# A change to a kernel

A Trainium2 kernel in raw Bass. Each change is traced through the code before it is run; then its result is given, and at the end why.

## The inputs

From the reference program:

~~~python
D_MODEL = 1024
BATCH = 1
SEQ = 256
DEPTH = 2
GRID_W = 64
CTX_LEN = 256
N_EVEN = (DEPTH + 1) // 2
N_ODD = DEPTH // 2
EPS = 1e-6
ROPE_HEAD_DIM = 64
ROPE_FREQS = ROPE_HEAD_DIM // 4
ROPE_BASE = 10000.0
SC_WIDTH = D_MODEL // 2
DA_HEADS = 4
DA_HEAD_DIM = ROPE_HEAD_DIM
DA_V_DIM = 2 * DA_HEAD_DIM
DA_QK_WIDTH = DA_HEADS * 2 * DA_HEAD_DIM
DA_WIDTH = DA_HEADS * DA_V_DIM
Q_BLOCK = 128
EVEN_SPLITS = (SC_WIDTH, 2 * SC_WIDTH, 3 * SC_WIDTH, 3 * SC_WIDTH + DA_QK_WIDTH, 3 * SC_WIDTH + 2 * DA_QK_WIDTH)
EVEN_IN = 3 * SC_WIDTH + 2 * DA_QK_WIDTH + DA_WIDTH
EVEN_OUT = SC_WIDTH + DA_WIDTH
POOL_WINDOWS = (2, 4, 8, 16)
POOL_RADII = tuple(w // 2 for w in POOL_WINDOWS)
POOL_GROUPS = 4
POOL_WIDTH = D_MODEL // 2
POOL_GROUP_DIM = POOL_WIDTH // POOL_GROUPS
RET_HEADS = 4
RET_QK_DIM = ROPE_HEAD_DIM
RET_V_DIM = 2 * RET_QK_DIM
RET_QK_WIDTH = RET_HEADS * RET_QK_DIM
RET_WIDTH = RET_HEADS * RET_V_DIM
RET_CHUNK = 128
ODD_OUT = POOL_WIDTH + RET_WIDTH
TOP_K = 4
def setup_inputs(seed=0):
    out = dict(first_inputs(seed))
    for name, value in second_inputs(seed + 1).items():
        if name != "x":
            out[name + "_2"] = value
    return out
def setup_inputs(seed=0):
    import zlib
    import numpy as np
    out = dict(_drawn_inputs(seed))
    spreads = {}
    factors = {'da_q_norm': 5.52,
     'da_k_norm': 4.811,
     'da_lq1': 7.666,
     'da_lk1': 8.0,
     'da_lq2': 6.449,
     'da_lk2': 8.0,
     'da_subln_g': 2.728,
     'pool_scale': 3.641,
     'ret_gn_g': 6.269,
     'ffn_conv_b': 8.0,
     'g_post_mix_2': 2.937,
     'attn_norm_w_2': 2.945,
     'hgrn_lb_2': 3.703,
     'hgrn_norm_w_2': 6.402,
     'g_post_ffn_2': 4.393,
     'b_router_2': 4.231,
     'b_gu_2': 8.0,
     'b_down_2': 8.0}
    for name, (base, spread) in spreads.items():
        noise = np.random.default_rng([zlib.crc32(name.encode()), seed]).standard_normal(out[name].shape)
        drawn = base * np.exp(spread * noise) if base else spread * noise
        out[name] = __import__('jax').numpy.asarray(drawn.astype(out[name].dtype))
    for name, factor in factors.items():
        out[name] = (out[name] * factor).astype(out[name].dtype)
    return out
~~~

## The kernel

This version passes the check below. Parts that the changes do not touch are left out, as marked.

~~~python
from contextlib import ExitStack
import numpy as np
import concourse.bass as bass
from concourse import mybir
ALU = mybir.AluOpType
ACT = mybir.ActivationFunctionType
AX = mybir.AxisListType
F32 = mybir.dt.float32
I32 = mybir.dt.int32
P = 128
D = 1024
DC = D // P
S = 256
# ... lines 14 to 33 left out
TAB = [("ones", 256), ("eps", 1), ("ident", 128), ("bd64", 128), ("rot", 128), ("cos", 256), ("sin", 256),
# ... lines 35 to 46 left out
def tables():
# ... lines 48 to 50 left out
    t["ones"] = np.ones((P, 2 * P))
# ... lines 52 to 82 left out
def program(nc, xin, vec, tab, late, brouter, mod_w, ev_w_in, ev_w_out, od_w_in, od_w_out, pool_w,
            ffn_w_up, ffn_w_down, w_ada, w_in2, w_out2, w_router, w_gu, w_down, out):
    with ExitStack() as ctx:
# ... lines 86 to 90 left out
        xT = sb("xT", [P, DC, T2])
        hT = sb("hT", [P, DC, T2])
# ... lines 93 to 96 left out
        modv = sb("modv", [P, 3, 48, 2])
        gsc = sb("gsc", [P, 6, DC, 2])
# ... lines 99 to 115 left out
        ident, ones, bd64, rotm = C("ident"), C("ones", 0, P), C("bd64"), C("rot")
# ... lines 117 to 134 left out
        def G(name):
            if name not in names:
                names[name] = sem(name)
            return names[name]
# ... lines 139 to 165 left out
        NORM = [(0, 0, T2), (0, 3, T2), (1, 0, T2), (1, 3, S), (2, 0, S), (2, 3, S)]
# ... lines 167 to 196 left out
        ST = [[big[:, 21 + n // 4, P * (n % 4):P * (n % 4) + P] for n in range(8)],
              [hT[:, 4 + n // 2, S + P * (n % 2):S + P * (n % 2) + P] for n in range(8)]]
# ... lines 199 to 221 left out
        SGT = big[:, 12, 0:S]
        SEL = big[:, 12, S:S + 2 * CAP].rearrange("p (t s) -> p t s", t=2)
        SGS = big[:, 23, 0:4 * CAP].rearrange("p (t s) -> p t s", t=2)
        OH = big[:, 23, 4 * CAP:6 * CAP].rearrange("p (l s) -> p l s", l=2)
        BG = tmp[:, 1, :]
        BD = tmp[:, 2, 0:S]
        GT = tmp[:, 4, 0:S]
        posn = big[:, 13, 0:64].rearrange("p (t e) -> p t e", t=2)
        gate = big[:, 13, 64:128].rearrange("p (t e) -> p t e", t=2)
        offt = big[:, 13, 128:128 + MAXB + 1]
        lg = big[:, 13, 192:256].rearrange("p (t e) -> p t e", t=2)
        lr = big[:, 13, 256:320].rearrange("p (t e) -> p t e", t=2)
        msk = big[:, 13, 320:384].rearrange("p (t e) -> p t e", t=2)
        cum = big[:, 13, 384:416]
        rt = big[:, 13, 416:512]
        le = big[:, 14, 0:NE]
        le2 = big[:, 14, NE:2 * NE]
        col = big[:, 14, 2 * NE:2 * NE + 3]
        diag = big[:, 15, 0:2 * (MAXB + 1)]
        LP = GL[:, 0:S]
        pgain = sm[:, 112:120]
        NPAIR = FC
        HSUM = [wring[:, NARROW + i // 2, 1024 * (i % 2):1024 * (i % 2) + 1024].rearrange("p (k s) -> p k s", k=4)
                for i in range(4)]
        WSUM = [wring[:, NARROW + 2 + i, :].rearrange("p (t k n) -> p t k n", t=4, k=4) for i in range(2)]
        PART = [[wring[:, NARROW + 4, 768 * i + S * x:768 * i + S * x + S] for x in range(3)] for i in range(2)]
        COUT = [tmp[:, 4:6, :], big[:, 22:24, :]]
        PRODUCTS = {}
        order = 0
        for i in range(NPAIR + 1):
            for name in (("first", "t4", "t2", "t1", "b21", "t3") if i == 0 else
                         ("first", "b22", "t2", "t1", "b21", "t3", "t4")):
                who = i - 1 if name == "b22" else i
                if 0 <= who < NPAIR:
                    order += 1
                    PRODUCTS[who, name] = order
        def pair_banks(i, half):
            return [bank[4 * (i % 2) + x][:, 0:half] for x in range(4)]
        PAIR_SLOT = {}
        SUMMED = [(0, 5)] + [(1, part) for part in range(5)] + [(2, 1), (2, 2)]
        at_half = [wring[:, NARROW + i // 2, D * (i % 2):D * (i % 2) + D] for i in range(10)]
        MODW = at_half[0:3]
        LATEW, LATE_SUM = [wring[:, 9, 0:D], wring[:, 9, D:], wring[:, 10, 0:D]], [wring[:, 11, 0:D], wring[:, 11, D:]]
        ACC = [at_half[6:8], at_half[3:5], at_half[5:7], at_half[7:8], at_half[8:9], at_half[9:10],
               LATE_SUM[0:1], LATE_SUM[1:2]]
        summed = [0]
        for i in range(8):
            for t in range(8):
                summed.append(summed[-1] + len(ACC[i]))
        def mod_tile(n):
            return (LATEW if n >= 48 else MODW)[n % 3]
# ... lines 273 to 278 stand in the diff
            pending = [0]
            def mm(o, l, r, start, stop, inc=None):
                ins = pe.matmul(o, l, r, start=start, stop=stop, skip_group_check=True)
                if inc is not None:
                    ins.then_inc(inc, 1)
                elif pending[0]:
                    ins.then_inc(w_used, 1)
                    pending[0] -= 1
                return ins
            def claim(key, b=None):
                if b is None:
                    b = ringbank[0] % 4
                    ringbank[0] += 1
                turn[key] = (b, turns[b])
                if turns[b]:
                    pe.wait_ge(bank_free[b], turns[b])
                turns[b] += 1
                return bank[b], bank_full[b]
            def slot(src):
                stream.append(src)
                i, uses = place()
                pe.wait_ge(w_full[i], 16 * (uses + 1))
                return wring[:, i, :]
            def done():
                pending[0] += 1
            def stat(key, mat, srcs, waits):
                bk, fl = claim(key)
                for i, s in enumerate(srcs):
                    waits(i)
                    last = i == len(srcs) - 1
# ... lines 309 to 316 stand in the diff
                    modulation(*IN_NORM[n])
                if n == 1:
                    turn_rows(0, 5)
            seen = [0]
# ... lines 321 to 327 stand in the diff
                for s in range(4):
                    ws = slot((w[:, 2 * s:2 * s + 2, D * part:D * part + D], 2048)).rearrange("p (k n) -> p k n", k=2)
                    for k in range(2):
                        t = 2 * s + k
                        for g in range(4):
                            mm(bk[32 * g:32 * g + 32, 0:256], cs[:, t, :], ws[:, k, 256 * g:256 * g + 256],
                               t == 0, t == 7, fl if t == 7 and g == 3 else None)
                    done()
            def reduce(m, part):
                i = SUMMED.index((m, part))
                ws = ACC[i]
                if i == 0:
                    pe.wait_ge(G("sel_set"), 1)
                pe.wait_ge(G("mod_acc"), summed[8 * i + 8])
                bk, fl = claim(("mr", m, part), 4 + part % 2)
                for x, acc in enumerate(ws):
                    last = x == len(ws) - 1
                    w = 2 if m == 2 else x
                    for g in range(4):
                        mm(bk[32 * g:32 * g + 32, 0:256], sel[:, 32 - w:64 - w], acc[:, 256 * g:256 * g + 256],
                           x == 0, last, fl if last and g == 3 else None)
            def turn_rows(m, part):
                freed(pe, ("mr", m, part))
                bk, fl = claim(("mod", m, part), 6 if m == 0 or (m == 1 and part % 2 == 0) else 7)
                for i in range(2):
                    ins = pe.transpose(bk[:, P * i:P * i + P], rows[:, part % 2, P * i:P * i + P], ident)
                ins.then_inc(fl, 1)
            def project(keys, src, n, T, wait=True, first=0, tok0=0):
                ws = slot(src).rearrange("p (k n) -> p k n", k=8)
                for cc, key in enumerate(keys):
                    bk, fl = claim(key)
                    for k in range(DC):
                        if wait:
                            hwait(n, k)
                        mm(bk[:, 0:T], ws[:, k, P * cc:P * cc + P], hT[:, k, tok0:tok0 + T],
                           k == 0, k == DC - 1, fl if k == DC - 1 else None)
                done()
            def project_rows(tag, w, c0, n, tiles, cols=range(2)):
                for s in cols:
                    ws = slot(colsrc(w, c0 + 256 * s)).rearrange("p (k n) -> p k n", k=8)
                    for tt in tiles:
                        bk, fl = claim((tag, s, tt))
                        for k in range(DC):
                            hwait(n, k)
                            mm(bk[:, 0:256], hT[:, k, P * tt:P * tt + P], ws[:, k, :],
                               k == 0, k == DC - 1, fl if k == DC - 1 else None)
                    done()
            def contract(tag, w, srcs, T, waits, behind=None, between=None):
                ng = (len(srcs) + 7) // 8
                for pair in range(4):
                    b2 = [claim((tag, 2 * pair + cc)) for cc in range(2)]
                    for g in range(ng):
                        k0, k1 = 8 * g, min(8 * g + 8, len(srcs))
                        ws = slot(colsrc(w, 256 * pair, 256, k0, k1)).rearrange("p (k n) -> p k n", n=256)
                        for cc in range(2):
                            for k in range(k0, k1):
# ... lines 384 to 386 left out
                                mm(b2[cc][0][:, 0:T], ws[:, k - k0, P * cc:P * cc + P], srcs[k],
# ... lines 388 to 393 left out
            def ffn_seven(l, T):
                n, half = 1 + 2 * l, T // 2
# ... lines 396 to 404 left out
                def moving(kh, th):
                    return [hT[:, 4 * kh + k, half * th:half * th + half] for k in range(4)]
# ... lines 407 to 476 left out
                contract(("dn", l), ffn_w_down[l], [big[:, j, 0:T] for j in range(FC)], T,
# ... lines 478 to 491 left out
            mm(bk[:, 0:2], ones[0:64, :], sm[0:64, 0:2], True, True, fl)
            win = ev_w_in[0]
            def qk_stat(c):
                freed(pe, ("qk", c))
                stat(("qks", c), bd64, [tmp[:, c % 2, :]], lambda i: None)
# ... lines 497 to 538 left out
            def fill(u, held):
                ws = held.rearrange("p (k n) -> p k n", k=8)
                if u < 4:
                    bk, fl = claim(("v0", 1, u))
                    for k in range(DC):
                        mm(bk[:, 0:256], hT[:, k, P * u:P * u + P], ws[:, k, :], k == 0, k == DC - 1,
                           fl if k == DC - 1 else None)
                else:
                    part, j = FILL[u]
                    bk, fl = claim(("g", part, j))
                    for k in range(DC):
                        mm(bk[:, :], ws[:, k, P * (j % 2):P * (j % 2) + P], hT[:, k, :], k == 0, k == DC - 1,
# ... lines 551 to 566 left out
            for h in range(4):
                stat(("os", h), ones, [hT[:, h, :]], lambda i: pe.wait_ge(G("o_squared"), h + 1))
# ... lines 569 to 615 left out
            for h in range(4):
                stat(("ros", h), ones, [hT[:, h, 0:S]], lambda i: freed(pe, ("ro", h)))
# ... lines 618 to 723 left out
            for c in range(4):
# ... lines 725 to 727 left out
                stat(("as2", c), bd64, [hT[:, c, S:T2]], taken)
# ... lines 729 to 731 left out
            for h in range(4):
                stat(("or2", h), ones, [hT[:, 4 + h, 0:S]], lambda i: freed(pe, ("or", h)))
            contract("wo2", w_out2[0], CAT2, S, lambda k: pe.wait_ge(G("cat2"), k + 1))
            stat("post", ones, [hT[:, c, 0:S] for c in range(DC)], lambda c: freed(pe, ("wo2", c)))
# ... lines 736 to 750 left out
            for k in range(DC):
                s = k % 4
                hwait(5, k)
                mm(bk[NE * s:NE * s + NE, 0:S], wr[:, k, :], hT[:, k, 0:S], k < 4, k >= 4, fl if k == DC - 1 else None)
            freed(pe, "lp")
            for tt in range(2):
                bk, fl = claim(("lg", tt))
                mm(bk[:, 0:NE], LP[:, P * tt:P * tt + P], C("fold4"), True, False)
                mm(bk[:, 0:NE], ones[0:1, :], brow[0:1, :], False, True, fl)
            def turn_h2(tt):
                for g in range(2):
                    bk, fl = claim(("h2", tt, g), 6 + g)
                    for i in range(4):
                        ins = pe.transpose(bk[:, P * i:P * i + P], hT[:, 4 * g + i, P * tt:P * tt + P], ident)
# ... lines 765 to 768 left out
            for tt in range(2):
                bk, fl = claim(("rank", tt))
                mm(bk[:, 0:NE], C("tri"), msk[:, tt, :], True, tt == 0, fl if tt == 0 else None)
                if tt:
                    mm(bk[:, 0:NE], ones, msk[:, 0, :], False, True, fl)
            bk, fl = claim("count")
            for tt in range(2):
                mm(bk[:, 0:NE], ones, msk[:, tt, :], tt == 0, tt == 1, fl if tt else None)
# ... lines 777 to 779 left out
            mm(bk[:, 0:2 * (MAXB + 1)], ones, diag, True, True, fl)
# ... lines 781 to 786 left out
            base = len(stream)
            MOE["slot0"] = base
            for s in range(RING):
                place()
            def wslot(s, e):
                i, uses, last = places[base + s]
# ... lines 793 to 814 left out
            def turn_act(hf):
                for c in (2 * hf, 2 * hf + 1):
# ... lines 817 to 825 left out
            def bias():
                for hf, i in ((0, 0), (1, 1), (0, 1), (1, 0)):
                    rows_of = slice(64 * hf, 64 * hf + 64)
                    xmm(halves(bank[4 + hf], i), OH[rows_of, i, :], BG[rows_of, :], True, False)
# ... lines 830 to 900 left out
                pe.wait_ge(G("m_sgt"), b)
                token_ids(b + 3, G("moe_used"))
                def banks_read():
                    pe.wait_ge(G("m_oh"), b + 2)
                    pe.wait_ge(G("m_lin_in"), b + 1)
                pe.wait_ge(G("m_yk"), b)
                scatter(None, banks_read)
                bias()
                pe.wait_ge(G("m_act"), b + 1)
                turn_act(0)
                pe.wait_ge(G("m_tok"), b + 1)
                turn_act(1)
                down(e, b + 1)
            pe.wait_ge(G("m_xg"), nblk + 1)
            pe.wait_ge(G("m_gs"), nblk)
            flip(bank[7], SGS.rearrange("p t s -> p (t s)"), 2, G("m_gt"))
            pe.wait_ge(G("m_sgt"), nblk)
            pe.wait_ge(G("m_yk"), nblk)
            scatter(G("moe_done"))
            pe.wait_ge(G("m_lin_in"), nblk)
            for n, c in enumerate((0, 1, 2, 3, 6, 7, 4, 5)):
                if c < 6:
                    pe.wait_ge(G("fin_sq_act"), c + 1)
                else:
                    pe.wait_ge(G("fin_sq_dve"), 1)
                mm(bank[4][:, 0:S], ones, hT[:, c, 0:S], n == 0, n == DC - 1, G("fin_stat") if n == DC - 1 else None)
        @block.scalar
        def _(act):
            chain = [0]
            def link(ins):
                chain[0] += 1
                ins.then_inc(G("act_chain"), 1)
                act.wait_ge(G("act_chain"), chain[0])
            def A(o, i, f, **kw):
                return act.activation(o, i, f, **kw)
            def rstd(key, o, n, width):
                bk = full(act, key)
                r = A(o, bk[:, 0:width], ACT.Ln, scale=1.0 / n, bias=C("eps"))
                release(r, key)
                freed(act, key)
                return A(o, o, ACT.Exp, scale=-0.5)
            def logs():
                act.preload_act_table_set("natural_log_exp_and_others")
            def norm_root(n, ready):
                m, part, T = NORM[n]
                if n in (0, 2, 4):
                    logs()
                for c in range(DC):
                    ready(c)
                    A(hT[:, c, 0:T], xT[:, c, 0:T], ACT.Square).then_inc(G("x_squared"), 1)
                rstd(("stat", n), tmp[:, 0, 0:T], D, T).then_inc(G("rstd"), 1)
# ... lines 952 to 963 stand in the diff
                norm_root(n, ready)
                if n == 1:
                    take_rows(0, 5)
                norm_affine(n)
            def ffn_seven(l, T):
                half = T // 2
                for i in range(NPAIR + 1):
                    if i < NPAIR:
                        act.wait_ge(G(f"st_prod{l}"), PRODUCTS[i, "first"])
                        if i >= 2:
                            act.wait_ge(G(f"st_c22{l}"), i - 1)
                        A(PART[i % 2][0][:, 0:half], pair_banks(i, half)[0], ACT.Copy).then_inc(G(f"st_p1{l}"), 1)
                    jj = (i - 1) // 2
                    if i % 2:
                        act.wait_ge(G(f"st_out{l}"), i)
                        act.wait_ge(G(f"st_c11{l}"), i)
                        for c in range(2):
                            j = 2 * jj + c
                            if j >= 4:
                                act.wait_ge(G(f"st_act{l}"), j - 3)
                            A(tmp[:, j % 4, 0:T], COUT[0][:, c, 0:T], ACT.Identity, scale=V1(f"fcw_{l}", FC + j),
                              bias=V1(f"fcb_{l}", j)).then_inc(G(f"ffn_mid{l}"), 1)
                    if i < NPAIR:
                        act.wait_ge(G(f"st_prod{l}"), PRODUCTS[i, "b21"])
                        if i >= 2:
                            if i % 2:
                                act.wait_ge(G(f"st_act{l}"), 2 * jj)
                            else:
                                act.wait_ge(G(f"st_conv{l}"), i // 2)
                        A(COUT[i % 2][:, 0, 0:half], pair_banks(i, half)[0], ACT.Copy).then_inc(G(f"st_c11{l}"), 1)
                    if i % 2:
                        act.wait_ge(G(f"st_conv{l}"), jj + 1)
                        for j in (2 * jj, 2 * jj + 1):
                            A(tmp[:, j % 4, 0:T], tmp[:, j % 4, 0:T], ACT.Silu).then_inc(G(f"ffn_silu{l}"), 1)
            in_rows = {}
            def take_rows(m, part):
                bk = full(act, ("mr", m, part))
                if part % 2 in in_rows:
                    full(act, in_rows[part % 2])
                in_rows[part % 2] = ("mod", m, part)
                release(A(rows[:, part % 2, :], bk[:, 0:256], ACT.Copy), ("mr", m, part))
            act.dma_start(vecs[:, 0:VLATE], vec[:, 0:VLATE]).then_inc(G("vecs_in"), 16)
            act.dma_start(tabs[:, 0:TLATE], tab[:, 0:TLATE]).then_inc(G("tabs_in"), 16)
            act.wait_ge(G("vecs_in"), 16)
            act.wait_ge(G("cs_zero"), 1)
            A(cs[:, :, 0:2], V("cin").rearrange("p (t w) -> p t w", w=2), ACT.Silu)
            A(cs[:, :, 2], V("c2"), ACT.Silu).then_inc(G("cond"), 1)
            act.wait_ge(G("tabs_in"), 16)
            act.wait_ge(G("x_loaded"), 16)
            norm_root(0, lambda c: None)
            take_rows(0, 0)
            take_rows(0, 1)
            norm_affine(0)
# ... lines 1017 to 1037 left out
                release(A(Vt(tt)[:, 256 * s:256 * s + 256], bk[:, 0:256], ACT.Copy), ("v0", s, tt))
            act.dma_start(vecs[:, VLATE:], vec[:, VLATE:]).then_inc(G("late_params"), 16)
            act.dma_start(tabs[:, TLATE:], tab[:, TLATE:]).then_inc(G("late_params"), 16)
            for tt in range(4):
                take_v(0, tt)
            def exps(u):
                h, qt = UNITS[u]
                w = T2 if qt < 2 else S
                act.wait_ge(G("att_max"), u + 1)
                if u >= 2:
                    full(act, ("pt", u - 2))
                for m in range(2):
                    bk = full(act, ("s", u, m))
                    release(A(tmp[:, 2 * (u % 2) + m, 0:w], bk[:, 0:w], ACT.Exp, scale=0.125,
                              bias=sm[:, 8 + 8 * (u % 2) + m:9 + 8 * (u % 2) + m],
                              accum_out=sm[:, 10 + 8 * (u % 2) + m:11 + 8 * (u % 2) + m]), ("s", u, m))
            def copy_pt(u):
                h, qt = UNITS[u]
                w = T2 if qt < 2 else S
                bk = full(act, ("pt", u))
                if u >= 2:
                    full(act, ("o", u - 2))
                release(A(tmp[:, 4 + u % 2, 0:w], bk[:, 0:w], ACT.Copy), ("pt", u))
            def copy_o(u):
                h, qt = UNITS[u]
                bk = full(act, ("o", u))
                release(A(Oh(h)[:, P * qt:P * qt + P], bk[:, 0:P], ACT.Copy), ("o", u))
            def copy_c(j):
                bk = full(act, ("g", 1, j))
                release(A(big[:, 20 + j, :], bk[:, :], ACT.Copy), ("g", 1, j))
            for u in range(len(UNITS) + 2):
                if u < len(UNITS):
                    exps(u)
                if u < 4:
                    take_v(1, u)
                if u in FILL and FILL[u][0] == 1:
                    copy_c(FILL[u][1])
                if 1 <= u <= len(UNITS):
                    copy_pt(u - 1)
                if u >= 2:
                    copy_o(u - 2)
            freed(act, ("o", len(UNITS) - 1))
            full(act, ("g", 0, 3))
            for h in range(4):
                A(hT[:, h, :], Oh(h), ACT.Square).then_inc(G("o_squared"), 1)
            for h in range(4):
                rstd(("os", h), tmp[:, h, :], P, T2).then_inc(G("o_rstd"), 1)
            norm(1, lambda c: freed(act, ("wo0", c)))
            act.wait_ge(G("late_params"), 32)
            ffn_seven(0, T2)
# ... lines 1088 to 1093 stand in the diff
            def decay(h):
                if h:
                    act.wait_ge(G("rd_done"), h)
                else:
                    act.wait_ge(G("dist"), 1)
                A(RD[h], DISTF, ACT.Exp, scale=sm[:, 24 + h:25 + h])
                A(EXPB, DISTB, ACT.Exp, scale=sm[:, 28 + h:29 + h]).then_inc(G("decays"), 1)
            decay(0)
            for i in range(2):
                bk = full(act, ("rk", i))
                release(A(RK[i], bk[:, :], ACT.Copy), ("rk", i))
            decay(1)
            for i in range(2):
                bk = full(act, ("rq", i))
                release(A(RQ[i], bk[:, 0:S], ACT.Copy, scale=0.125), ("rq", i))
            decay(2)
            for s in range(2):
                for tt in range(4):
                    bk = full(act, ("v1", s, tt))
                    release(A(RV[tt][:, 256 * s:256 * s + 256], bk[:, 0:256], ACT.Copy), ("v1", s, tt))
                if s == 0:
                    decay(3)
            for j in range(4):
                bk = full(act, ("rg", j))
                release(A(RG[j], bk[:, 0:S], ACT.Silu), ("rg", j))
            for g in range(4):
                bk = full(act, ("rp", g))
                release(A(RCAT[g], bk[:, 0:S], ACT.Copy), ("rp", g))
            for h in range(4):
                bk = full(act, ("ro", h))
                A(RO[h], bk[:, 0:S], ACT.Copy)
                release(A(hT[:, h, 0:S], bk[:, 0:S], ACT.Square), ("ro", h))
            logs()
            for h in range(4):
                rstd(("ros", h), RS[h], P, S).then_inc(G("ro_rstd"), 1)
            norm(3, lambda c: freed(act, ("wo1", c)))
            ffn_seven(1, S)
            take_rows(2, 1)
            take_rows(2, 2)
            act.wait_ge(G("lb_diff"), 1)
            A(sm[:, 32:36], sm[:, 32:36], ACT.Sigmoid).then_inc(G("lb"), 1)
            norm(4, lambda c: freed(act, (("dn", 1), c)))
            for h in range(4):
                bk = full(act, ("frg", h))
                release(A(KE[h], bk[:, 0:S], ACT.Sigmoid), ("frg", h))
            for h in range(4):
                bk = full(act, ("qr", h))
                release(A(QE[h], bk[:, 0:S], ACT.Silu), ("qr", h))
            for j in range(4):
                bk = full(act, ("grg", j))
# ... lines 1144 to 1178 left out
            def a_take(u):
# ... lines 1180 to 1184 left out
                release(A(a2_heads(hT[:, :, S:T2], u), o, ACT.Square), ("ao", u))
# ... lines 1186 to 1190 left out
            def take_or(h):
                bk = full(act, ("or", h))
                A(OR[h], bk[:, 0:S], ACT.Copy)
                release(A(hT[:, 4 + h, 0:S], bk[:, 0:S], ACT.Square), ("or", h))
# ... lines 1195 to 1229 left out
            for c in range(DC):
                bk = full(act, ("wo2", c))
                A(Y2[c], bk[:, 0:S], ACT.Copy, scale=pgain[:, c:c + 1])
                release(A(hT[:, c, 0:S], bk[:, 0:S], ACT.Square), ("wo2", c))
# ... lines 1234 to 1263 left out
            def take_act(n):
                for hf in range(2):
                    act.wait_ge(G("m_at"), 2 * n + hf - 1)
                    A(AC[:, S * hf:S * hf + S], bank[6 + hf][:, S * hf:S * hf + S], ACT.Copy).then_inc(G("m_ac"), 1)
# ... lines 1268 to 1284 left out
            for c in range(6):
                A(hT[:, c, 0:S], bank[c // 2][:, S * (c % 2):S * (c % 2) + S], ACT.Square).then_inc(G("fin_sq_act"), 1)
# ... lines 1287 to 1290 left out
        def _(dve):
# ... lines 1292 to 1303 left out
            MUL, ADD, SUB = ALU.mult, ALU.add, ALU.subtract
            def modulation(m, part):
# ... lines 1306 to 1308 left out
                mv = modv[:, m, 8 * part:8 * part + 8, :].rearrange("p (g i) w -> p g i w", i=2)
# ... lines 1310 to 1314 left out
                if part % 3 == 1:
                    freed(dve, key)
                    gain = (("n1_0", "n2_0"), ("n1_1", "n2_1"), ("gpm", "gpf"))[m][part // 3]
                    STT(gsc[:, 2 * m + part // 3, :, 0:w], modv[:, m, 8 * part:8 * part + 8, 0:w], 1.0,
                        V(gain).unsqueeze(2).to_broadcast([P, DC, w]), ADD, MUL).then_inc(G("gsc"), 1)
            def norm(n):
                T = NORM[n][2]
                dve.wait_ge(G("rstd"), n + 1)
                for c in range(DC):
                    TT(hT[:, c, 0:T], xT[:, c, 0:T], tmp[:, 0, 0:T], MUL).then_inc(G("x_scaled"), 1)
            def residual(tag, m, part, T):
                for c in range(DC):
                    bk = full(dve, (tag, c))
                    for hf in range(T // S):
                        ins = STT(xT[:, c, S * hf:S * hf + S], bk[:, S * hf:S * hf + S],
                                  modv[:, m, 8 * part + c, hf:hf + 1], xT[:, c, S * hf:S * hf + S], MUL, ADD)
                    release(ins, (tag, c))
            def seg(ap, T):
                return ap[:, 0:T].rearrange("p (g s) -> p g s", s=S)
            def accumulate(m, part, ts=range(8)):
                i = SUMMED.index((m, part))
                for t in ts:
                    n = 8 * i + t
                    dve.wait_ge(G(f"modw_in{n % 3}"), 16 * (n // 3 + 1))
                    for x, acc in enumerate(ACC[i]):
                        w = 2 if m == 2 else x
                        if t:
                            dve.wait_ge(G("mod_acc"), summed[n - 1] + x + 1)
                            ins = STT(acc, mod_tile(n), cs[:, t, w:w + 1], acc, MUL, ADD)
                        else:
                            ins = TS(acc, mod_tile(n), cs[:, t, w:w + 1], None, MUL)
                        ins.then_inc(G("mod_acc"), 1)
            def residual_pair(tag, m, part, pair, T):
                for c in (2 * pair, 2 * pair + 1):
                    bk = full(dve, (tag, c))
                    for hf in range(T // S):
                        ins = STT(xT[:, c, S * hf:S * hf + S], bk[:, S * hf:S * hf + S],
                                  modv[:, m, 8 * part + c, hf:hf + 1], xT[:, c, S * hf:S * hf + S], MUL, ADD)
                    release(ins, (tag, c))
            def weight_sums(l, i):
                at, uses, last = places[PAIR_SLOT[l, i]]
                ws = wring[:, at, :].rearrange("p (k n) -> p k n", k=8)
                b11, b12, b21, b22 = ws[:, 0:4, 0:P], ws[:, 0:4, P:], ws[:, 4:8, 0:P], ws[:, 4:8, P:]
                t1, t2, t3, t4 = (WSUM[i % 2][:, t] for t in range(4))
                dve.wait_ge(w_full[at], 16 * (uses + 1))
                if i >= 2:
                    dve.wait_ge(G(f"st_prod{l}"), PRODUCTS[i - 2, "t4"])
                link(TT(t1, b12, b11, SUB))
                link(TT(t2, b22, t1, SUB))
                TT(t3, b22, b12, SUB)
                TT(t4, t2, b21, SUB).then_inc(G(f"st_wsum{l}"), 1)
            def ffn_seven(l, T):
# ... lines 1367 to 1373 stand in the diff
                    TT(HSUM[2][:, :, 0:half], hT[:, 0:4, 0:half], hT[:, 0:4, half:T], SUB).then_inc(G(f"st_hsum{l}"), 1)
                    dve.wait_ge(G(f"st_hsum{l}"), 1)
                    TT(HSUM[3][:, :, 0:half], hT[:, 4:8, 0:half], HSUM[1][:, :, 0:half], SUB).then_inc(G(f"st_hsum{l}"), 1)
                def u2(i):
                    p1, q2, q3 = [t[:, 0:half] for t in PART[i % 2]]
                    dve.wait_ge(G(f"st_p1{l}"), i + 1)
                    dve.wait_ge(G(f"st_prod{l}"), PRODUCTS[i, "t2"])
                    TT(q2, pair_banks(i, half)[1], p1, ADD).then_inc(G(f"st_u2{l}"), 1)
                def lower(i):
                    x0, x1, y0, y1 = pair_banks(i, half)
                    p1, q2, q3 = [t[:, 0:half] for t in PART[i % 2]]
                    dve.wait_ge(G(f"st_prod{l}"), PRODUCTS[i, "t3"])
                    link(TT(q3, x1, p1, ADD))
                    TT(COUT[i % 2][:, 1, half:T], y0, q3, ADD).then_inc(G(f"st_c22{l}"), 1)
                    dve.wait_ge(G(f"st_prod{l}"), PRODUCTS[i, "t4"])
                    TT(COUT[i % 2][:, 0, half:T], q3, y1, SUB)
                def upper(i):
                    dve.wait_ge(G(f"st_prod{l}"), PRODUCTS[i, "b22"])
                    TT(COUT[i % 2][:, 1, 0:half], pair_banks(i, half)[2], PART[i % 2][1][:, 0:half], ADD).then_inc(G(f"st_out{l}"), 1)
                def convolve(jj):
                    for c in range(2):
                        j = 2 * jj + c
                        t, co = seg(tmp[:, j % 4, :], T), seg(COUT[0][:, c, :], T)
                        dve.wait_ge(G(f"ffn_mid{l}"), j + 1)
                        link(STT(t[:, :, 1:S], co[:, :, 0:S - 1], V1(f"fcw_{l}", j), t[:, :, 1:S], MUL, ADD))
                        ins = STT(t[:, :, 0:S - 1], co[:, :, 1:S], V1(f"fcw_{l}", 2 * FC + j), t[:, :, 0:S - 1], MUL, ADD)
                    ins.then_inc(G(f"st_conv{l}"), 1)
                def gate(jj):
                    dve.wait_ge(G(f"st_out{l}"), 2 * jj + 2)
                    dve.wait_ge(G(f"st_c11{l}"), 2 * jj + 2)
                    for c in range(2):
                        j = 2 * jj + c
                        dve.wait_ge(G(f"ffn_silu{l}"), j + 1)
                        TT(big[:, j, 0:T], tmp[:, j % 4, 0:T], COUT[1][:, c, 0:T], MUL).then_inc(G(f"st_act{l}"), 1)
                if l == 0:
                    full(dve, ("mr", 0, 5))
                hidden_sums()
                if l == 0:
                    modulation(0, 5)
                for i in range(NPAIR):
                    if i + 1 < NPAIR:
                        weight_sums(l, i + 1)
                    if i:
                        upper(i - 1)
                        if i % 2 == 0:
                            gate(i // 2 - 1)
                    u2(i)
                    if i % 2:
                        convolve(i // 2)
                    lower(i)
# ... lines 1424 to 1541 left out
            dve.wait_ge(G("x_scaled"), 3 * DC)
# ... lines 1543 to 1571 left out
            for g, r in enumerate((1, 2, 4, 8)):
                cs_, w_ = tmp[:, 4, 0:S], tmp[:, 4, S:T2]
                freed(dve, ("rp", g))
                link(v.tensor_tensor_scan(cs_, C("ones"), RCAT[g], 0.0, MUL, ADD))
# ... lines 1576 to 1680 left out
            TT(pgain, V("gqm"), modv[:, 2, 16:24, 0], MUL).then_inc(G("pgain"), 1)
# ... lines 1682 to 1728 left out
            link(v.tensor_tensor_scan(cum, C("ones", 0, NE), nb, 0.0, MUL, ADD))
# ... lines 1730 to 1786 left out
                dve.wait_ge(G("m_prod"), n)
                dve.wait_ge(G("m_sig"), n)
                TT(AV, LI, SI, MUL).then_inc(G("m_act"), 1)
            def take_ids(n, held):
                dve.wait_ge(G("m_rows"), n + 1)
                if held is not None:
                    dve.wait_ge(G("m_xn"), held)
                v.tensor_copy(ITOK[0:1, :], bank[7][0:1, 0:CAP]).then_inc(G("m_tok"), 1)
            def take_y(n):
                dve.wait_ge(G("m_y"), n)
                v.tensor_copy(YK, bank[6][:, :]).then_inc(G("m_yk"), 1)
            dve.wait_ge(G("tables"), 2)
            nblk = dve.value_load(itab[0:1, 2, MAXB:MAXB + 1], min_val=NE, max_val=MAXB - 1)
            one_hot(0)
            select(0, 0)
            e1 = dve.value_load(itab[0:1, 0, 1:2], min_val=0, max_val=NE - 1)
            dve.wait_ge(G("m_rows"), 1)
            select(e1, 1)
            take_x(1)
            activate(1, e1)
            e2 = dve.value_load(itab[0:1, 0, 2:3], min_val=0, max_val=NE - 1)
            dve.wait_ge(G("m_rows"), 2)
            select(e2, 2)
            take_x(2)
            take_ids(2, None)
            with dve.Fori(1, nblk) as b:
                ep = dve.value_load(itab[0:1, 0, bass.ds(b - 1, 1)], min_val=0, max_val=NE - 1)
                en = dve.value_load(itab[0:1, 0, bass.ds(b + 1, 1)], min_val=0, max_val=NE - 1)
                es = dve.value_load(itab[0:1, 0, bass.ds(b + 2, 1)], min_val=0, max_val=NE - 1)
                take_y(b)
                gselect(ep, b - 1, b)
                dve.wait_ge(G("m_rows"), b + 2)
                select(es, b + 2)
                activate(b + 1, en)
                take_ids(b + 2, b)
            fgain = sm[:, 112:120]
            TT(fgain, V("gqf"), modv[:, 2, 40:48, 0], MUL)
            el = dve.value_load(itab[0:1, 0, bass.ds(nblk - 1, 1)], min_val=0, max_val=NE - 1)
            gselect(el, nblk - 1, nblk)
            take_y(nblk)
            dve.wait_ge(G("moe_done"), 1)
            link(v.tensor_copy(big[:, 19, :], bank[3][:, :]))
            y = big[:, 19, :].rearrange("p (c s) -> p c s", s=S)
            TT(hT[:, 6:8, 0:S], y, y, MUL).then_inc(G("fin_sq_dve"), 1)
            dve.wait_ge(G("fin_rstd"), 1)
            for c in range(DC):
                ins = STT(YF[c], bank[c // 2][:, S * (c % 2):S * (c % 2) + S], fgain[:, c:c + 1], tmp[:, 0, 0:S], MUL, MUL)
                if c < DC - 1:
                    ins.then_inc(G("y_final"), 1)
                else:
                    link(ins)
# ... lines 1838 to 1843 stand in the diff
            nblk = pool.value_load(itab[0:1, 2, MAXB:MAXB + 1], min_val=NE, max_val=MAXB - 1)
            with pool.Fori(1, nblk) as b:
                pool.wait_ge(G("m_tok"), b)
                pool.wait_ge(G("m_xg"), b + 1)
                pool.tensor_tensor(PACE, IDS[0:1, 0:1], IDS[0:1, 1:2], ALU.add)
                for g in range(CAP // 16):
                    _, toks = nc.values_load_multi_w_load_instructions(
                        ITOK[0:1, 16 * g:16 * g + 16], engines=[pool.engine], min_val=0, max_val=S - 1,
                        skip_runtime_bounds_check_because="each is 0 or the number of one token, below S")
                    for i, t in enumerate(toks):
                        s = 16 * g + i
                        ins = pool.tensor_copy(target[:, :, :, s:s + 1], source[:, :, :, bass.ds(t, 1)])
                ins.then_inc(G("m_xn"), 1)
            for c in range(DC - 1):
                pool.wait_ge(G("y_final"), c + 1)
                pool.tensor_tensor(xT[:, c, 0:S], xT[:, c, 0:S], YF[c], ALU.add).then_inc(G("x_final"), 1)
        @block.sync
        def _(sp):
            sp.dma_start(xT[:, :, :], xin).then_inc(G("x_loaded"), 16)
            n0 = MOE["slot0"]
            def load(n, src, w):
                i = places[n][0]
                sp.dma_start(wring[:, i, 0:w] if len(src.shape) == 2 else
                             wring[:, i, 0:w].rearrange("p (k n) -> p k n", k=src.shape[1]),
                             src).then_inc(w_full[i], 16)
            def wait_free(n):
                i, uses, last = places[n]
                if last >= 0:
                    sp.wait_ge(w_used, min(last + 1, n))
                if last == PAIR_SLOT["back", 0]:
                    for part in range(5):
                        full(sp, ("mr", 1, part))
                if last == PAIR_SLOT["back", 1]:
                    full(sp, ("mr", 2, 1))
                    full(sp, ("mr", 2, 2))
            def load_mod(n):
                m, part = SUMMED[n // 8]
                t = n % 8
                if n == 0:
                    sp.wait_ge(w_used, PAIR_SLOT["free"])
                if n == 8:
                    sp.wait_ge(G("st_prod0"), PRODUCTS[NPAIR - 1, "b22"])
                    sp.wait_ge(G("st_out0"), NPAIR)
                if n == 48:
                    sp.wait_ge(G("st_prod1"), PRODUCTS[NPAIR - 1, "b22"])
                    sp.wait_ge(G("st_out1"), NPAIR)
                if n >= 3:
                    sp.wait_ge(G("mod_acc"), summed[n - 2])
                w = (mod_w[0], mod_w[1], w_ada[0])[m].rearrange("(p t) n -> p t n", t=8)
                sp.dma_start(mod_tile(n), w[:, t, D * part:D * part + D]).then_inc(G(f"modw_in{n % 3}"), 16)
            at = PAIR_SLOT["down", 0] + NARROW - 1
# ... lines 1895 to 1922 left out
def columns(a):
    return np.asarray(a).reshape(-1, P).T
def kernel(**inputs):
# ... lines 1926 to 1951 left out
    xin = x.T.reshape(DC, P, T2).transpose(1, 0, 2)
# ... lines 1953 to 1963 left out
    return r.results[0]["out_x"].T.reshape(1, S, D)
~~~

## The check

Each version is built for the chip and then run in the instruction-level simulator with its race detector on. The run must end, and the outputs must be finite and agree with the reference within bounds. A version can fail by a data race, a semaphore race, a deadlock, NaN or inf, wrong values, a read of memory that it has not written, or a refusal by the build. The simulator fills memory that was never written with NaN and refuses most reads of bytes that still belong to an earlier tile. The race detector takes semaphore waits and drains, with what follows from them, as order. Queue order serves between TensorE's matmuls and transposes, except in the row-tile case below; on another engine it does not order a compute instruction's write after an earlier compute instruction's read, whatever the distance. It also counts as data races, when nothing orders them, two engines on one PSUM bank and 32-partition quadrant, reads included; two matmuls from different row tiles of one tiling mode into one bank and quadrant; and two Pool instructions in which different Q7 cores both read or both write the same 16 partitions, the cores being counted from each operand's start partition. A wait on an engine's compute instruction covers its earlier compute instructions. Most reads of SBUF or PSUM bytes last written under another tensor's name are refused, padding included.

## Change 1, to the kernel above

~~~diff
--- before.py
+++ after.py
@@ -273,6 +273,7 @@
         MOE = {}
         FILL = {4 + 6 * pr + 2 * i + j: (part, 2 * pr + j) for pr in range(2) for i, part in enumerate((1, 2, 0))
                 for j in range(2)}
+        SUMS_FIRST = (1, 2, 3, 4)
         IN_NORM = {1: (1, 5), 2: (2, 0), 3: (2, 3), 4: (2, 4)}
         @block.tensor
         def _(pe):
@@ -309,8 +310,16 @@
                     mm(bk[:, 0:s.shape[-1]], mat, s, i == 0, last, fl if last else None)
             def norm(n):
                 T = NORM[n][2]
-                stat(("stat", n), ones, [hT[:, c, 0:T] for c in range(DC)],
-                     lambda c: pe.wait_ge(G("x_squared"), DC * n + c + 1))
+                if n in SUMS_FIRST:
+                    def squares(i):
+                        if i == 0:
+                            pe.wait_ge(G("squares_summed"), 5 * (SUMS_FIRST.index(n) + 1))
+                        else:
+                            pe.wait_ge(G("x_squared"), DC * n + 6 + i)
+                    stat(("stat", n), ones, [hT[:, c, 0:T] for c in (0, 6, 7)], squares)
+                else:
+                    stat(("stat", n), ones, [hT[:, c, 0:T] for c in range(DC)],
+                         lambda c: pe.wait_ge(G("x_squared"), DC * n + c + 1))
                 if n == 1:
                     reduce(0, 5)
                 if n in IN_NORM:
@@ -321,7 +330,10 @@
             def hwait(n, c):
                 if DC * n + c + 1 > seen[0]:
                     seen[0] = DC * n + c + 1
-                    pe.wait_ge(G("h_ready"), seen[0])
+                    if c % 2:
+                        pe.wait_ge(G("h_odd"), 4 * n + c // 2 + 1)
+                    else:
+                        pe.wait_ge(G("h_even"), 4 * n + c // 2 + 1)
             def modulation(m, part):
                 w = (mod_w[0], mod_w[1], w_ada[0])[m].rearrange("(p t) n -> p t n", t=8)
                 bk, fl = claim(("mr", m, part), 7)
@@ -952,12 +964,12 @@
             def norm_affine(n):
                 m, part, T = NORM[n]
                 act.wait_ge(G("gsc"), n + 1)
-                for c in range(DC):
+                for c in range(0, DC, 2):
                     act.wait_ge(G("x_scaled"), DC * n + c + 1)
                     for hf in range(T // S):
                         ins = A(hT[:, c, S * hf:S * hf + S], hT[:, c, S * hf:S * hf + S], ACT.Identity,
                                 scale=gsc[:, n, c, hf:hf + 1], bias=modv[:, m, 8 * part + c, hf:hf + 1])
-                    ins.then_inc(G("h_ready"), 1)
+                    ins.then_inc(G("h_even"), 1)
                 if n in IN_NORM:
                     take_rows(*IN_NORM[n])
             def norm(n, ready):
@@ -1088,6 +1100,7 @@
             for part in range(5):
                 take_rows(1, part)
             norm(2, lambda c: freed(act, (("dn", 0), c)))
+            act.wait_ge(G("x_scaled"), 3 * DC)
             act.dma_start(xT[:, 2:DC, S:T2], late.rearrange("p (k s) -> p k s", s=S)).then_inc(G("late_loaded"), 16)
             link(A(sm[:, 24:32], vecs[:, VOFF["decf"][0]:VOFF["decf"][0] + 8], ACT.Exp))
             link(A(sm[:, 24:32], sm[:, 24:32], ACT.Copy, scale=-1.0))
@@ -1367,7 +1380,8 @@
                 n, half = 1 + 2 * l, T // 2
                 def hidden_sums():
                     for k in range(4):
-                        dve.wait_ge(G("h_ready"), DC * n + 5 + k)
+                        dve.wait_ge(G("h_even"), 4 * n + 3 + k // 2)
+                        dve.wait_ge(G("h_odd"), 4 * n + 2 + (k + 1) // 2)
                         link(TT(HSUM[0][:, k, 0:half], hT[:, k, half:T], hT[:, 4 + k, half:T], ADD))
                         ins = TT(HSUM[1][:, k, 0:half], HSUM[0][:, k, 0:half], hT[:, k, 0:half], SUB)
                     ins.then_inc(G(f"st_hsum{l}"), 1)
@@ -1838,6 +1852,28 @@
                     TT(xT[:, c, 0:S], xT[:, c, 0:S], YF[c], ADD).then_inc(G("x_last"), 1)
         @block.gpsimd
         def _(pool):
+            def sum_squares(n):
+                T, base = NORM[n][2], 5 * SUMS_FIRST.index(n)
+                for c in range(1, 6):
+                    pool.wait_ge(G("x_squared"), DC * n + c + 1)
+                    if c > 1:
+                        pool.wait_ge(G("squares_summed"), base + c - 1)
+                    pool.tensor_tensor(hT[:, 0, 0:T], hT[:, 0, 0:T], hT[:, c, 0:T], ALU.add).then_inc(
+                        G("squares_summed"), 1)
+            def norm_affine(n):
+                m, part, T = NORM[n]
+                pool.wait_ge(G("gsc"), n + 1)
+                for c in range(1, DC, 2):
+                    pool.wait_ge(G("x_scaled"), DC * n + c + 1)
+                    for hf in range(T // S):
+                        ins = pool.tensor_scalar(hT[:, c, S * hf:S * hf + S], hT[:, c, S * hf:S * hf + S],
+                                                 gsc[:, n, c, hf:hf + 1], modv[:, m, 8 * part + c, hf:hf + 1],
+                                                 ALU.mult, ALU.add)
+                    ins.then_inc(G("h_odd"), 1)
+            for n in range(len(NORM)):
+                if n in SUMS_FIRST:
+                    sum_squares(n)
+                norm_affine(n)
             source = hT.rearrange("p (i c) t -> p i c t", i=2)
             target = XN.rearrange("p (c i s) -> p i c s", c=4, i=2)
             pool.wait_ge(G("tables"), 2)
~~~

### Trace

1. Hunks in order.
 - New tuple `SUMS_FIRST = (1, 2, 3, 4)`.
 - PE `norm`: for those n the stat matmuls take hT chunks 0, 6, 7, with waits on `squares_summed` and `x_squared`.
 - PE `hwait`: `h_ready` splits into `h_odd` and `h_even`.
 - ACT `norm_affine`: even chunks only, incrementing `h_even`.
 - ACT: new wait `x_scaled >= 3 * DC` before the DMA into `xT[:, 2:DC, S:T2]`.
 - DVE `hidden_sums`: two waits replace one.
 - Pool: `norm_affine` runs for six norms, and `sum_squares` for those in `SUMS_FIRST`, before the MoE work, touching hT, gsc, modv.

2. Counts of `squares_summed`. Each `sum_squares` does c = 1..5, so five increments. n=1: base 0, values 1..5; PE waits 5*(0+1) = 5. n=2: base 5, PE waits 10. n=4: base 15, PE waits 20. For c=2 Pool waits base+1, for c=5 base+4, so each read of hT chunk 0 follows completion of the previous write. Only Pool increments this semaphore. The counts agree.

3. Counts of `x_squared`. ACT makes eight increments per norm. Pool at c waits 8n+c+1, which covers chunk c and chunk 0. PE at i=1 waits 8n+7 (chunk 6), at i=2 waits 8n+8 (chunk 7). The sum 0+1+...+5 sits in chunk 0, and 6 and 7 are added by the matmul, so all eight squares enter once. `start` is i==0 and `stop` is i==2, with the `bank_full` increment on the last.

4. Does DVE overwrite squares that Pool still reads? DVE `norm` writes `hT[:, c, 0:T]` after `rstd >= n+1`. That comes from ACT after the stat bank is full, from the last matmul, which PE issues after `squares_summed` reaches its total. Pool's reads and writes are therefore complete. For n=0 and 5 Pool sums nothing and PE reads all eight chunks as before.

5. Pool affine. n=0: wait `gsc >= 1`, c=1 waits x_scaled 2, c=3 waits 4, c=7 waits 8. n=2: c=7 waits 24. n=5: c=7 waits 48. For T=512 both halves run and the increment is on the second; the wait covers the first. Four `h_odd` increments per norm. gsc is incremented after parts 1 and 4, whose part 0 or 3 columns of modv come earlier on DVE; ACT uses the same threshold for the same columns. At n=4 the column index is hf=0 only. The formula is x*gsc+modv, equal to ACT Identity with scale and bias.

6. Do Pool's own accesses collide? In `sum_squares` it reads chunks 1, 3, 5, then in `norm_affine` writes them. A queue does not order that write after the read, but the x_scaled wait descends from squares_summed through PE, ACT and DVE. Every operand starts at partition 0, so each Q7 core stays on its own 16 partitions, as the Trainium skill's GPSIMD page describes the split. All operands are SBUF; no PSUM is touched. Scalars are fp32 [P,1] columns, in the argument order of the DVE `TS` calls.

7. PE `hwait`. With n=0: c=0 waits even 1, c=1 odd 1, c=2 even 2, c=7 odd 4. n=3: c=6 waits even 16, c=7 waits odd 16. Totals of 4(n+1) are reachable. A wait for one parity no longer covers the other, so is a chunk ever skipped? `seen` would skip it only if a later chunk were asked for first. `project`, `project_rows` and the router loop call k = 0..7 in order. `fill` has no wait, but it follows the norm 0 projections. The calls within PE `ffn_seven` are left out, so their order is not printed; nothing shown asks out of order.

8. `hidden_sums`, n=1. k=0 needs chunks 0 and 4: even 4+3=7 covers 0, 2, 4. k=1 needs 1 and 5: odd 4+2+1=7 covers 1, 3, 5. k=2 needs 2 and 6: even 8, all evens. k=3 needs 3 and 7: odd 4+2+2=8. HSUM[2] then reads chunks with all waits passed. For n=3 the values are 15, 15, 16, 16. Correct.

9. What went with ACT's wait on chunk 7? ACT formerly knew x_scaled 8n+8; now it knows 8n+7. Two buffers DVE reads for chunk 7 are at stake: xT and `tmp[:, 0]`. The DMA over xT after norm 2 has the added wait 24, exactly 8*2+8. Later ACT writes of `tmp[:, 0]`: in the FFN at i=1 they follow `st_out`, a DVE increment later than the scaling on that engine, hence covering it. After norm 0, projection banks are filled only when PE has passed h_odd 4, itself after Pool's x_scaled 8. `exps` lies behind those. After norm 4 the `frg` banks are behind `project`, likewise. ACT lines after norm 5 are left out.

10. ACT's later writes into hT odd chunks, now last written by Pool: `o_squared` follows attention banks, themselves after PE passed h_odd 4. Norm 2 squares follow `freed(("dn", 0), c)`, behind PE products and DVE sums that waited h_odd 8. `ro` squares follow banks computed from projections of norm 2. All are ordered through PE, including the second half, since the increment comes after it.

11. Deadlock? Pool runs affine 0, sums 1, affine 1, and so on to affine 5, then `tables`. Sums for n need only ACT squares of norm n; ACT squares of norm n need prior stages, which need h_odd of n-1, already produced. Within `norm`, PE's `reduce` and row turns come after the stat and are not needed by Pool's sums of that norm. The MoE waits on Pool come later than norm 5. No cycle.

12. Pool's MoE copy reads hT: its wait on `tables` precedes it as before. Its own odd chunks were read by the PE router matmuls after h_odd 24, and the router results feed the tables, so the chain includes completion of the Pool writes. Two more semaphore names net; the total cannot be formed from printed lines.

13. Weighing: no fault followed from the printed code. The riskiest access is the DMA over `xT[:, 2:DC, S:T2]` against DVE's chunk 7 read, closed by `act.wait_ge(G("x_scaled"), 3 * DC)`. Next is the parity split in `hwait`, closed by ascending k in the printed callers, with the FFN's calls unseen. The forecast is a pass.

Verdict before the run: it passes the check (chance of passing: 80 in 100).

### Result

The version passed the check. It also gave the right result on a Trainium2 chip.

## Why change 1 passed

A near version failed with a data race:

~~~text
RaceCondition: Single-core race (core 0)
WRITE(xT) without proper synchronization with prior op READ(xT) which is DVE instruction #593, but this WRITE is only synchronized with DVE instructions through #592. The current op is SDMA packets on HWDGE queue of Activation (qActDynamicHW) engines 0,1,2,3,4,5,6,7,8,9,10,11,12,13,14,15 (#6 on engine 0).
Prior Instruction I-7300 : DVE TensorTensor out=[dt.float32@hT_set+3584:[[4096, 128], [1, 512]]] in=[dt.float32@xT_set+3584:[[4096, 128], [1, 512]], dt.float32@tmp_set:[[3072, 128], [1, 512]]] op=AluOpType.mult  update:S[x_scaled]++1
[cut]
~~~

From that version to this one:

~~~diff
--- before.py
+++ after.py
@@ -1101,4 +1101,5 @@
                 take_rows(1, part)
             norm(2, lambda c: freed(act, (("dn", 0), c)))
+            act.wait_ge(G("x_scaled"), 3 * DC)
             act.dma_start(xT[:, 2:DC, S:T2], late.rearrange("p (k s) -> p k s", s=S)).then_inc(G("late_loaded"), 16)
             link(A(sm[:, 24:32], vecs[:, VOFF["decf"][0]:VOFF["decf"][0] + 8], ACT.Exp))
~~~

The easiest place to break is the late load on ACT's queue, `act.dma_start(xT[:, 2:DC, S:T2], ...)`, because it overwrites columns that DVE reads while scaling norm 2. Formerly ACT waited on `x_scaled` for all eight chunks. Its `norm_affine` now runs `range(0, DC, 2)`, so its last wait there is 8*2+6+1 = 23, which covers only through chunk 6. Chunk 7 needs 24.

The added `act.wait_ge(G("x_scaled"), 3 * DC)` supplies exactly 24, on the engine that issues the DMA.

The near version lacks only that line. Its message names DVE #593, which reads `xT_set+3584` (7*512, chunk 7) and carries `S[x_scaled]++1`. The DMA there was ordered only through #592. The deciding rule, that a write needs an order after the earlier read, comes from the check and the message. The wait counts come from the code.

The other moved orders also hold. Pool's sums end before PE's stat through `squares_summed` 5, 10, 15, 20. DVE scales only after `rstd`, which descends from that stat. PE takes each parity from its own semaphore, with ascending k in the printed callers. `hidden_sums` waits even 7, 7, 8, 8 and odd 6, 7, 7, 8 for n=1, which cover chunks k and 4+k.

The trace in hindsight. The forecast was right. Step 9 decided it: "ACT formerly knew x_scaled 8n+8; now it knows 8n+7", closed by the wait of 24 before the DMA, the very line whose absence raced in the near version. Step 7 rested on left-out lines for the call order in PE `ffn_seven` and for where `fill` runs. Step 5 rested on them for the order of the modulation parts on DVE, and steps 9 and 12 for the ACT lines after norm 5 and the semaphore total. The passing build and run settle those doubts for the simulator, and the chip gave the right result as well.

To carry over. When part of an engine's loop moves to another engine, recount the highest semaphore value the first engine still waits for, and check it against each later write or DMA that engine issues over the buffers that loop's waits had covered.
